# A change to a kernel

A Trainium2 kernel in raw Bass. Each change is traced through the code before it is run; then its result is given, and at the end why.

## The inputs

From the reference program:

~~~python
D_MODEL = 1024
BATCH = 1
SEQ = 512
DEPTH = 1
HGRN_KDIM = 128
HGRN_VDIM = 128
HGRN_HEADS = D_MODEL // HGRN_KDIM
HGRN_WIDTH = HGRN_HEADS * HGRN_KDIM
GLA_CHUNK = 64
SG_CHUNK = 128
SG_GROUP_CH = 128
SG_GROUPS = D_MODEL // SG_GROUP_CH
SG_WIDTH = SG_GROUPS * SG_GROUP_CH
IN_SPLITS = (HGRN_WIDTH, HGRN_WIDTH, HGRN_WIDTH, HGRN_WIDTH, HGRN_WIDTH,
             SG_WIDTH, SG_WIDTH, SG_WIDTH, D_MODEL, D_MODEL)
IN_WIDTH = 5 * HGRN_WIDTH + 3 * SG_WIDTH + 2 * D_MODEL
RMS_EPS = 1e-6
LN_EPS = 1e-5
LB_FLOOR = 1e-20
CHUNK = 64
MIX_WIDTH = D_MODEL
POOL_WIDTH = MIX_WIDTH // 2
POOL_WINDOWS = (2, 4, 8, 16)
POOL_GROUP = POOL_WIDTH // len(POOL_WINDOWS)
ATTN_HEADS = 8
HEAD_DIM = (MIX_WIDTH - POOL_WIDTH) // ATTN_HEADS
ATTN_WIDTH = ATTN_HEADS * HEAD_DIM
IDX_HEADS = 8
IDX_DIM = 64
TOPK_MAX = 256
Q_BLOCK = 128
ROPE_THETA = 10000.0
MEM_TOKENS = 256
MEM_HEADS = 4
MEM_HEAD_DIM = 128
MEM_WIDTH = MEM_HEADS * MEM_HEAD_DIM
N_GROUPS = 4
EXPERTS_PER_GROUP = 8
def setup_inputs(seed=0):
    out = dict(first_inputs(seed))
    for name, value in second_inputs(seed + 1).items():
        if name != "x":
            out[name + "_2"] = value
    return out
def setup_inputs(seed=0):
    import zlib
    import numpy as np
    out = dict(_drawn_inputs(seed))
    spreads = {}
    factors = {'ln_b': 3.783,
     'q_norm_2': 5.612,
     'k_norm_2': 4.76,
     'idx_k_norm_2': 3.475,
     'xattn_norm_2': 5.247,
     'mem_norm_2': 4.311,
     'xattn_q_norm_2': 5.267,
     'xattn_k_norm_2': 7.776,
     'router_group_b_2': 19.16,
     'router_expert_b_2': 35.247,
     'ffn_norm_2': 8.0}
    for name, (base, spread) in spreads.items():
        noise = np.random.default_rng([zlib.crc32(name.encode()), seed]).standard_normal(out[name].shape)
        drawn = base * np.exp(spread * noise) if base else spread * noise
        out[name] = __import__('jax').numpy.asarray(drawn.astype(out[name].dtype))
    for name, factor in factors.items():
        out[name] = (out[name] * factor).astype(out[name].dtype)
    return out
~~~

## The kernel

This version passes the check below. Parts that the changes do not touch are left out, as marked.

~~~python
from contextlib import ExitStack
import numpy as np
import concourse.bass as bass
from concourse import mybir
ALU = mybir.AluOpType
ACT = mybir.ActivationFunctionType
AX_X = mybir.AxisListType.X
F32 = mybir.dt.float32
I32 = mybir.dt.int32
P = 128
T = 512
D = 1024
# ... lines 13 to 25 left out
EXPERTS = 32
EPG = 8
CAP = 64
PAIRS = EXPERTS // 2
SLOT_ROUNDS = T // CAP
# ... lines 31 to 71 left out
    slot, before = UG_SLOT[unit]
# ... lines 73 to 75 left out
class Chain:
# ... lines 77 to 82 left out
    def restart(self):
        self.eng.wait_ge(self.sem, self.n)
        self.eng.sem_clear(self.sem)
        self.n = 0
# ... lines 87 to 226 left out
def gla_stage(core, yaT, vg, uT, gT):
# ... lines 228 to 230 left out
    with ExitStack() as ctx:
# ... lines 232 to 276 left out
        with nc.Block() as block:
# ... lines 278 to 456 left out
            def _(act):
# ... lines 458 to 476 left out
                chain.restart()
                for i in range(HEADS - 1):
# ... lines 479 to 500 left out
                    chain.restart()
# ... lines 502 to 625 left out
            def _(dve):
# ... lines 627 to 645 left out
                chain.restart()
# ... lines 647 to 649 left out
                chain.restart()
# ... lines 651 to 653 left out
                chain.restart()
                for i in range(1, HEADS - 1):
# ... lines 656 to 659 left out
                    chain.restart()
# ... lines 661 to 959 left out
def rope_stage(core, name, tiles, norm, dst, first, J, base=0, z=None, ahead=()):
    nc, dram, hT = core.nc, core.dram, core.hT
    turns = tiles // J
    with ExitStack() as ctx:
# ... lines 964 to 973 left out
        with nc.Block() as block:
            @block.sync
            def _(sp):
                if turns > 1:
                    with sp.Fori(0, turns - 1) as i:
                        for j in range(J):
                            src = w[bass.ds(sp.snap(i * J + (J + j)), 1)].rearrange("d p c -> p (d c)")
# ... lines 981 to 985 left out
            def _(pe):
                with pe.Fori(0, turns) as i:
# ... lines 988 to 1003 left out
            def _(act):
                chain = Chain(act, ach)
                if norm:
                    nc.scalar.preload_act_table_set(LN_EXP)
                    with act.Fori(0, turns) as i:
# ... lines 1009 to 1018 left out
                        chain.restart()
            @block.vector
            def _(dve):
# ... lines 1022 to 1024 left out
                with dve.Fori(0, turns) as i:
# ... lines 1026 to 1034 left out
                    for j in range(J):
                        o = flat(dst[:, bass.ds(dve.snap(i * J + (first + j)), 1)])
# ... lines 1037 to 1043 left out
                    chain.restart()
# ... lines 1045 to 1261 left out
def attention_stage(core, name, qT, kT, v, y, tiles, dh, scale, widths, bias):
# ... lines 1263 to 1267 left out
    with ExitStack() as ctx:
# ... lines 1269 to 1277 left out
        qk, s_done, nm_done, p_done, t_done, t_out, o_done, y_out, dch = (core.sem(name + n) for n in (
            "qk", "s_done", "negmax", "probs", "turned", "turned_out", "o_done", "y_out", "dve_chain"))
        with nc.Block() as block:
            @block.tensor
            def _(pe):
# ... lines 1283 to 1299 left out
                def values(i, u, vcol):
# ... lines 1301 to 1303 left out
                    pe.wait_ge(y_out, i * U + (u + 1))
# ... lines 1305 to 1308 left out
                with pe.Fori(0, tiles // E) as i:
                    vcol = [pe.snap(i * (E * P) + n * dh) for n in range(E * HH)]
# ... lines 1311 to 1319 left out
            def _(act):
# ... lines 1321 to 1333 left out
                with act.Fori(0, tiles // E) as i:
# ... lines 1335 to 1340 left out
            def _(dve):
# ... lines 1342 to 1354 left out
                def store(i, u, ycol):
# ... lines 1356 to 1358 left out
                    nc.vector.tensor_scalar(y[:, b, bass.ds(ycol[e * HH + hh], dh)], pO[:, u % 2, 0:dh], rc[:, u:u + 1], None,
                                            ALU.mult).then_inc(y_out, 1)
                for n, s in enumerate((p_done, t_done, t_out, o_done, y_out)):
                    chain(nc.vector.tensor_copy(core.spare[:, 1:2], core.spare[:, 0:1]))
                    dve.engine_nop().then_inc(s, 2)
                chain.restart()
                with dve.Fori(0, tiles // E) as i:
                    at = [dve.snap(i * E + e) for e in range(E)]
                    ycol = [dve.snap(i * (E * P) + n * dh) for n in range(E * HH)]
# ... lines 1368 to 1380 left out
                    chain.restart()
def sparse_attention_stage(core, qkT, v, bias, yT, first):
# ... lines 1383 to 1386 left out
    with ExitStack() as ctx:
# ... lines 1388 to 1396 left out
        s_done, nm_done, p_done, n_done, t_done, t_out, o_done, y_out, dch = (core.sem("sa_" + n) for n in (
            "scores", "negmax", "probs", "normed", "turned", "turned_out", "o_done", "y_out", "dve_chain"))
        with nc.Block() as block:
            @block.tensor
            def _(pe):
# ... lines 1402 to 1422 left out
                def values(t):
                    pe.wait_ge(t_out, 2 * NB * (t + 1))
                    if t >= 1:
                        pe.wait_ge(y_out, t)
# ... lines 1427 to 1466 left out
            def _(dve):
# ... lines 1468 to 1487 left out
                def store(t):
                    dve.wait_ge(o_done, t + 1)
                    nc.vector.tensor_copy(yT[:, first + t], pO[:]).then_inc(y_out, 1)
# ... lines 1491 to 1554 left out
def moe_front_stage(core, omT, x_rows, gate, most, ix, ixg, hg, hg_in):
# ... lines 1556 to 1558 left out
    UNITS_N = SLOT_ROUNDS * EXPERTS
    h_rows = core.hT[:].rearrange("p k t -> p (k t)").rearrange("p (n d) -> p n d", d=D)
    with ExitStack() as ctx:
# ... lines 1562 to 1566 left out
        before, iota = sb("before", [P, P]), sb("iota", [P, UNITS_N])
# ... lines 1568 to 1590 left out
        with nc.Block() as block:
# ... lines 1592 to 1607 left out
            def _(pe):
# ... lines 1609 to 1645 left out
                for j in range(2 * NB):
                    for x in range(2):
                        units = unit_id[:, j].rearrange("p (u x) -> p u x", x=2)[:, :, x]
                        last = nc.tensor.matmul(pL[CAP * x:CAP * x + CAP, 0:PAIRS], at_slot[:, j], units, start=(j == 0),
# ... lines 1650 to 1652 left out
                for j in range(2 * NB):
                    for x in range(2):
                        units = at_unit[:, j].rearrange("p (u x) -> p u x", x=2)[:, PAIRS:, x]
                        last = nc.tensor.matmul(pR[CAP * x:CAP * x + CAP, PAIRS:P], slot_id[:, j], units, start=(j == 0),
# ... lines 1657 to 1701 left out
            def _(dve):
                chain = Chain(dve, dch)
                def first_max(out, key, x, value, table, where, width):
                    chain(nc.vector.tensor_reduce(value, x, AX_X, ALU.max))
                    chain(nc.vector.tensor_tensor(key, x, value.unsqueeze(2).to_broadcast([P, NB, width]),
# ... lines 1707 to 1762 left out
                def equal(out, n, value):
                    return nc.vector.tensor_tensor(out, iota[:, 0:n].unsqueeze(1).to_broadcast([P, 2 * NB, n]),
                                                   value[:].unsqueeze(2).to_broadcast([P, 2 * NB, n]), ALU.is_equal)
# ... lines 1766 to 1772 left out
                chain(nc.vector.tensor_scalar(ix[:, 0:PAIRS], pL[:, 0:PAIRS], 2.0 * T, None, ALU.add))
                nc.vector.tensor_scalar(ixg[:, 0:PAIRS], ix[:, 0:PAIRS], 1, None, ALU.arith_shift_right).then_inc(ix_ready, 1)
                equal(at_unit, UNITS_N, unit)
                chain(with_id(slot_id[:], at_slot[:], CAP))
                dve.engine_nop().then_inc(spread2, 1)
                dve.wait_ge(expo, 2)
                chain(nc.vector.tensor_reduce(m[:, 3], gx[:], AX_X, ALU.add))
                nc.vector.tensor_tensor(m[:, 5], m[:, 2], m[:, 1], ALU.subtract).then_inc(expo, 1)
                chain(nc.vector.tensor_reduce(m[:, 6, 0:1], pC, AX_X, ALU.max))
                chain(nc.vector.tensor_copy(most[:], m[:, 6, 0:1]))
                dve.wait_ge(expo, 4)
                chain(nc.vector.scalar_tensor_tensor(out=m[:, 4], in0=m[:, 5], scalar=1.0, in1=m[:, 3], op0=ALU.add,
                                                     op1=ALU.mult))
                chain(nc.vector.reciprocal(gate[:, :, 0], m[:, 4]))
                chain(nc.vector.tensor_tensor(gate[:, :, 1], gate[:, :, 0], m[:, 5], ALU.mult))
                dve.wait_ge(listed2, 1)
                chain(nc.vector.tensor_scalar(ix[:, PAIRS:P], pR[:, PAIRS:P], 2.0 * T, None, ALU.add))
                nc.vector.tensor_scalar(ixg[:, PAIRS:P], ix[:, PAIRS:P], 1, None, ALU.arith_shift_right)
    for j in range(KT):
        core.w_n[j] += 16
def experts_stage(core, most, ix, ixg, hg, hg_in):
    nc, dram = core.nc, core.dram
    with ExitStack() as ctx:
        def sb(n, shape, dt=F32):
            return ctx.enter_context(nc.sbuf_tensor("ex_" + n, shape, dt))
        ixc = sb("ix", [P, 7], I32)
        hgT = sb("rowsT", [P, KT, P])
        sa, hid, hidT = sb("silu", [P, 2, FF]), sb("hidden", [P, 2, FF]), sb("hiddenT", [P, 2, FF])
        ys = sb("y", [P, 2, D])
        preset = sb("preset", [P, 16])
        pG = ctx.enter_context(nc.psum_tensor("ex_p_gu", [P, 2, 512], F32))
        pT = ctx.enter_context(nc.psum_tensor("ex_p_T", [P, 2, 512], F32))
        pH = ctx.enter_context(nc.psum_tensor("ex_p_H", [P, 512], F32))
        pY = ctx.enter_context(nc.psum_tensor("ex_p_Y", [P, 2, 512], F32))
        y_out, y_free = [core.sem("y_stored"), core.sem("y_stored")], core.sem("y_free")
        ix_ready, t_done, ta_out, tb_out, gu_done, silu_done, hid_done, th_done, hT_done, d_done, ya, yb = (
            core.sem(n) for n in ("ix_ready", "rows_turned", "turned_a", "turned_b", "gate_up", "silu", "hidden",
                                  "hidden_turned", "hiddenT", "down", "y_a", "y_b"))
        gw, dw = core.gu_in, core.dn_in
        gu = [[core.pair_gu(e, h) for h in range(2)] for e in range(2)]
        dn = [core.pair_dn(e) for e in range(2)]
        dch, ach = core.sem("dve_chain"), core.sem("act_chain")
        with nc.Block() as block:
            @block.sync
            def _(sp):
                def run(r):
                    first, n = r * PAIRS, PAIRS
                    if not isinstance(r, int):
                        sp.wait_ge(gu_done, first)
                        sp.wait_ge(d_done, first)
                        core.first_pairs(sp, None)
                    with sp.Fori(0, n // 2 - 1) as i:
                        for e in range(2):
                            gu_src, dn_src = core.pair_weights(i * 2 + (2 + e))
                            done = sp.snap(i * 2 + (first + e + 1))
                            sp.wait_ge(gu_done, done)
                            core.load_pair_gu(sp, e, gu_src)
                            sp.wait_ge(d_done, done)
                            core.load_pair_dn(sp, e, dn_src)
                run(0)
                with sp.If(sp.value_load(most[0:1, 0:1], min_val=0, max_val=T) > CAP):
                    with sp.Fori(1, SLOT_ROUNDS) as r:
                        run(r)
            @block.gpsimd
            def _(pool):
                def column(src, u):
                    return src[:, u:u + 1] if isinstance(u, int) else src[:, bass.ds(u, 1)]
                def gather(u, e):
                    pool.wait_ge(t_done, u + 1)
                    chain(nc.gpsimd.tensor_copy(ixc[:, e:e + 1], column(ixg, u)))
                    nc.gpsimd.indirect_dma_start(
                        out=hg[:, e, :], out_offset=None, in_=core.h_rows[:],
                        in_offset=bass.IndirectOffsetOnAxis(ap=ixc[:, e:e + 1], axis=0),
                        bounds_check=T - 1, oob_is_err=False).then_inc(hg_in[e], 16)
                def scatter(u, e):
                    own = ixc[:, 2 + e:3 + e]
                    chain(nc.gpsimd.tensor_copy(own, column(ix, u)))
                    pool.wait_ge(ya, u + 2)
                    nc.gpsimd.tensor_tensor(ixc[:, 4:5], own, own, ALU.add)
                    pool.wait_ge(yb, u + 2)
                    nc.gpsimd.tensor_tensor(ixc[:, 5:6], own, own, ALU.add)
# ... lines 1854 to 1880 stand in the diff
            def _(pe):
                def turn(u, e, seq):
                    pe.wait_ge(hg_in[e], seq)
                    pe.wait_ge(ta_out, u + 1)
                    pe.wait_ge(tb_out, u + 1)
                    for k in range(KT):
                        last = nc.tensor.transpose(pT[:, k // 4, (k % 4) * P:(k % 4 + 1) * P],
                                                   hg[:, e, k * P:(k + 1) * P], core.ident[:])
                    last.then_inc(t_done, 1)
                def gate_up(u, e, w):
                    pe.wait_ge(ta_out, u + 2)
                    pe.wait_ge(tb_out, u + 2)
                    pe.wait_ge(hid_done, u + 1)
                    for k in range(KT):
                        if k % 4 == 0:
                            pe.wait_ge(gw[e][k // 4], w)
                        for x in range(2):
                            rows = slice(CAP * x, CAP * x + CAP)
                            last = nc.tensor.matmul(pG[rows, e, :], hgT[:, k, rows], gu[e][k // 4][:, x, k % 4, :],
                                                    start=(k == 0), stop=(k == KT - 1))
                    last.then_inc(gu_done, 1)
                def turn_hidden(u, e):
                    pe.wait_ge(hid_done, u + 3)
                    pe.wait_ge(hT_done, u + 1)
                    for f in range(FF // P):
                        last = nc.tensor.transpose(pH[:, f * P:(f + 1) * P], hid[:, e, f * P:(f + 1) * P],
                                                   core.ident[:])
                    last.then_inc(th_done, 1)
                def down(u, e, w):
                    pe.wait_ge(dw[e], w)
                    pe.wait_ge(hT_done, u + 2)
                    pe.wait_ge(ya, u + 1)
                    pe.wait_ge(yb, u + 1)
                    for half in range(2):
                        for f in range(FF // P):
                            for x in range(2):
                                rows = slice(CAP * x, CAP * x + CAP)
                                last = nc.tensor.matmul(pY[rows, half, :], hidT[:, e, f * P + CAP * x:f * P + CAP * x + CAP],
                                                        dn[e][:, x, f, half * 512:half * 512 + 512], start=(f == 0),
                                                        stop=(f == FF // P - 1))
                    last.then_inc(d_done, 1)
                def run(r):
                    first, n = r * PAIRS, PAIRS
                    h = r * (PAIRS // 2)
                    gate_up(first, 0, 16 * (h + 1))
                    turn(first + 1, 1, 16 * (h + 1))
                    turn_hidden(first, 0)
                    with pe.Fori(0, n // 2 - 1) as i:
                        u = pe.snap(i * 2 + (first + 1))
                        w = pe.snap(i * 16 + 16 * (h + 1))
                        gate_up(u, 1, w)
                        turn(u + 1, 0, w + 16)
                        down(u - 1, 0, w)
                        turn_hidden(u, 1)
                        gate_up(u + 1, 0, w + 16)
                        turn(u + 2, 1, w + 16)
                        down(u, 1, w)
                        turn_hidden(u + 1, 0)
                    u, w = first + n - 1, 16 * (h + n // 2)
                    gate_up(u, 1, w)
                    turn(u + 1, 0, w + 16)
                    down(u - 1, 0, w)
                    turn_hidden(u, 1)
                    down(u, 1, w)
                turn(0, 0, 16)
                run(0)
                with pe.If(pe.value_load(most[0:1, 0:1], min_val=0, max_val=T) > CAP):
                    with pe.Fori(1, SLOT_ROUNDS) as r:
                        run(r)
            @block.scalar
            def _(act):
                def silu(u, e):
                    act.wait_ge(gu_done, u + 1)
                    act.wait_ge(hid_done, u + 1)
                    nc.scalar.activation(sa[:, e], pG[:, e, 0:FF], ACT.Silu).then_inc(silu_done, 1)
                def copy_y(u, e):
                    act.wait_ge(d_done, u + 1)
                    act.wait_ge(y_free, u + 1)
                    nc.scalar.copy(ys[:, e, 0:512], pY[:, 0, :]).then_inc(ya, 1)
                def run(r):
                    first, n = r * PAIRS, PAIRS
                    silu(first, 0)
                    with act.Fori(0, n // 2 - 1) as i:
                        u = act.snap(i * 2 + (first + 1))
# ... lines 1965 to 1973 left out
                with act.If(act.value_load(most[0:1, 0:1], min_val=0, max_val=T) > CAP):
                    with act.Fori(1, SLOT_ROUNDS) as r:
                        run(r)
            @block.vector
            def _(dve):
                chain = Chain(dve, dch)
                def copy_rows(u):
                    dve.wait_ge(t_done, u + 3)
                    if not (isinstance(u, int) and u == 0):
# ... lines 1983 to 1987 left out
                def hidden(u, e):
                    dve.wait_ge(silu_done, u + 1)
                    if not (isinstance(u, int) and u == 0):
# ... lines 1991 to 1995 left out
                def copy_y(u, e):
                    dve.wait_ge(d_done, u + 1)
                    dve.wait_ge(y_free, u + 1)
                    nc.vector.tensor_copy(ys[:, e, 512:1024], pY[:, 1, :]).then_inc(yb, 1)
                def run(r):
                    first, n = r * PAIRS, PAIRS
# ... lines 2002 to 2004 left out
                    with dve.Fori(0, n // 2 - 1) as i:
                        u = dve.snap(i * 2 + (first + 1))
# ... lines 2007 to 2020 left out
                for j, (s, n) in enumerate(((ta_out, 1), (tb_out, 1), (t_done, 2), (hid_done, 2), (hT_done, 1), (ya, 1),
                                            (yb, 1), (y_free, 2))):
# ... lines 2023 to 2025 left out
                with dve.If(dve.value_load(most[0:1, 0:1], min_val=0, max_val=T) > CAP):
                    with dve.Fori(1, SLOT_ROUNDS) as r:
# ... lines 2028 to 2150 left out
def layout(inputs):
# ... lines 2152 to 2180 left out
    arr["w_gu"] = np.ascontiguousarray(gu.reshape(PAIRS, 2, 2, KT // 2, P, 2 * FF).transpose(0, 4, 2, 1, 3, 5)).reshape(
        PAIRS, P, 2, -1)
    arr["w_dn"] = np.ascontiguousarray(dw.reshape(PAIRS, 2, FF // P, P, D).transpose(0, 3, 1, 2, 4)).reshape(PAIRS, P, -1)
# ... lines 2184 to 2195 left out
def shape_constants():
# ... lines 2197 to 2226 left out
    extra["moe_iota"] = np.ascontiguousarray(np.broadcast_to(np.arange(SLOT_ROUNDS * EXPERTS, dtype=np.float32),
                                                             (P, SLOT_ROUNDS * EXPERTS)))
# ... lines 2229 to 2241 left out
~~~

## The check

Each version is built for the chip and then run in the instruction-level simulator with its race detector on. The run must end, and the outputs must be finite and agree with the reference within bounds. A version can fail by a data race, a semaphore race, a deadlock, NaN or inf, wrong values, a read of memory that it has not written, or a refusal by the build. The simulator fills memory that was never written with NaN and refuses most reads of bytes that still belong to an earlier tile.

## Change 1, to the kernel above

~~~diff
--- before.py
+++ after.py
@@ -1854,27 +1854,43 @@
                     nc.gpsimd.indirect_dma_start(
                         out=core.Y[:], out_offset=bass.IndirectOffsetOnAxis(ap=ixc[:, 2 + e:3 + e], axis=0),
                         in_=ys[:, e, :], in_offset=None, bounds_check=2 * T - 1, oob_is_err=False).then_inc(y_out[e], 16)
+                def y_is_out(e, value):
+                    pool.wait_ge(y_out[e], value)
+                    nc.gpsimd.tensor_tensor(ixc[:, 6:7], ixc[:, 2 + e:3 + e], ixc[:, 2 + e:3 + e], ALU.add).then_inc(y_free, 1)
                 def run(r):
                     first, n = r * PAIRS, PAIRS
-                    with pool.Fori(0, n // 2) as i:
-                        for e in range(2):
-                            u = pool.snap(i * 2 + (first + e))
-                            gather(u + 3, 1 - e)
-                            scatter(u, e)
-                            pool.wait_ge(y_out[e], i * 16 + 16 * (r * (n // 2) + 1))
-                            nc.gpsimd.tensor_tensor(ixc[:, 6:7], ixc[:, 2 + e:3 + e], ixc[:, 2 + e:3 + e],
-                                                    ALU.add).then_inc(y_free, 1)
+                    h = r * (n // 2)
+                    gather(first + 3, 1)
+                    scatter(first, 0)
+                    if not isinstance(r, int):
+                        y_is_out(1, h * 16)
+                    with pool.Fori(0, n // 2 - 1) as i:
+                        u = pool.snap(i * 2 + (first + 1))
+                        out = pool.snap(i * 16 + 16 * (h + 1))
+                        gather(u + 3, 0)
+                        scatter(u, 1)
+                        y_is_out(0, out)
+                        gather(u + 4, 1)
+                        scatter(u + 1, 0)
+                        y_is_out(1, out)
                         chain.restart()
+                    u = first + n - 1
+                    gather(u + 3, 0)
+                    scatter(u, 1)
+                    y_is_out(0, (h + n // 2) * 16)
+                    chain.restart()
                 chain = Chain(pool, ix_ready)
                 gather(1, 1)
                 gather(2, 0)
                 chain.restart()
                 run(0)
+                pool.wait_ge(y_out[1], 16 * (PAIRS // 2))
                 for e in range(2):
                     pool.wait_ge(hg_in[e], 16 * (PAIRS // 2 + 2 - e))
                 with pool.If(pool.value_load(most[0:1, 0:1], min_val=0, max_val=T) > CAP):
                     with pool.Fori(1, SLOT_ROUNDS) as r:
                         run(r)
+                    pool.wait_ge(y_out[1], 16 * (SLOT_ROUNDS * PAIRS // 2))
                     for e in range(2):
                         pool.wait_ge(hg_in[e], 16 * (SLOT_ROUNDS * PAIRS // 2 + 2 - e))
             @block.tensor
~~~

### Trace

1. The diff, hunk by hunk.
   - A new helper `y_is_out(e, value)` waits on `y_out[e]`, then runs a GpSimd add from `ixc[:, 2+e]` into `ixc[:, 6]` that increments `y_free`.
   - `run(r)` no longer has 8 trips of (gather, scatter, wait, release) for e = 0, 1. A head of `gather(first + 3, 1)` and `scatter(first, 0)` is peeled off, with `y_is_out(1, h * 16)` when r is a register.
   - The loop now has `n // 2 - 1` = 7 trips, each with two gathers, two scatters and two releases, then `chain.restart()`.
   - A tail follows: gather, scatter, `y_is_out(0, ...)`, `chain.restart()`.
   - After `run(0)`, and after the overflow loop, a wait on `y_out[1]` is added.
   - Touched: `ixc`, `hg`, `ys`, `core.Y`, and semaphores `t_done`, `ya`, `yb`, `hg_in`, `y_out`, `y_free`, `ix_ready` (the chain).

2. Operands of the helper. The add runs on GpSimd with `ixc` operands, all I32 in SBUF; it was there before with the same columns. It touches no PSUM. Legal.

3. Do the releases come in the order that `copy_y` expects? `copy_y(u, e)` waits `y_free >= u + 1`, and `y_free` is preset to 2. Unit u therefore needs u - 1 releases, the last being that of unit u - 2.
   - Trip i = 0: u = 1, `out` = 16. `scatter(1, 1)`, then `y_is_out(0, 16)` releases unit 0 (y_free 3); `scatter(2, 0)`, then `y_is_out(1, 16)` releases unit 1 (y_free 4).
   - Trip i = 3: u = 7, `out` = 64. `y_is_out(0, 64)` is the fourth even scatter, unit 6; `y_is_out(1, 64)` is unit 7.
   - Trip i = 6: u = 13, `out` = 112: units 12 and 13.
   - Tail: u = 15, `y_is_out(0, 128)` releases unit 14. Unit 15 is left to `y_is_out(1, 128)` of the next run, with h = 8.

   The total is 15 releases in `run(0)`, then 16 per later run. Counts agree.

4. Can two scatters be in flight on one `y_out[e]`? `scatter(2, 0)` follows `y_is_out(0, 16)`; `scatter(3, 1)` follows `y_is_out(1, 16)`; tail `scatter(15, 1)` follows `y_is_out(1, 112)`. Each parity has one outstanding DMA, which meets the Trainium skill's rule of one semaphore per in-flight slot. The same order protects `ixc[:, 2]` and `ixc[:, 3]` from being rewritten while a scatter reads them.

5. Is `ixc[:, e]` rewritten while a gather still reads its indices? `gather(4, 0)` waits `t_done >= 5`. With preset 2 that means turns 0, 1 and 2 are done, and `turn(2, 0)` itself waits for `hg_in[0] >= 32`, the full count of `gather(2, 0)`. So the older DMA has landed, and `hg[:, 0]` has been read.

6. Does the longer look-ahead make a cycle between engines on the first trip? In PE order: `turn(0)`, `gate_up(0)`, `turn(1)`, `turn_hidden(0)`, then in its loop `gate_up(1)`, `turn(2)`, `down(0)`.
   - `gather(3, 1)` needs `t_done >= 4`, that is `turn(1)`.
   - `scatter(0, 0)` needs `ya, yb >= 2`, that is `copy_y(0)` after `down(0)`; `turn(2)` in front of it needs `gather(2, 0)`, already issued.
   - `gather(4, 0)` needs `turn(2)`.
   - `scatter(1, 1)` needs `down(1)`, behind `turn(3)`, which needs `gather(3, 1)`, already issued.
   - `gather(5, 1)` needs `turn(3)`.
   - `scatter(2, 0)` needs `down(2)` in PE trip 2, behind `turn(4)`, which needs `gather(4, 0)`, issued.

   No cycle here.

7. The chain. `restart` is printed: `self.eng.wait_ge(self.sem, self.n)`, `self.eng.sem_clear(self.sem)`, `self.n = 0`. `n` is a Python count held while the code is traced, and the semaphore is live. The call's body is left out, but `restart` waiting for `n` and then clearing shows that `n` is the number of increments since the last clear; and `gather` depends on the call waiting for its copy before the DMA reads `ixc[:, e:e + 1]`. Each call therefore raises the semaphore by one and waits for the new `n`.

8. Question: is `n` zero where the traced loop body begins? Before `run(0)`, `gather(1, 1)` and `gather(2, 0)` take n to 2 and `chain.restart()` clears it. Then the new head runs `gather(first + 3, 1)`, with `chain(nc.gpsimd.tensor_copy(ixc[:, e:e + 1], column(ixg, u)))`, so n = 1; and `scatter(first, 0)`, with `chain(nc.gpsimd.tensor_copy(own, column(ix, u)))`, so n = 2. Nothing restarts between that and `with pool.Fori(0, n // 2 - 1) as i:`. The body is traced at n = 2.

9. The body's constants follow. `gather(u + 3, 0)` waits 3, `scatter(u, 1)` waits 4, `gather(u + 4, 1)` waits 5, `scatter(u + 1, 0)` waits 6, and the restart waits 6 and clears to 0. `Fori` is a device loop (the index is turned into registers by `pool.snap`), so these constants are the same on all 7 trips.

10. Run by hand.
    - Trip 0: `ix_ready` enters at 2 and goes 3, 4, 5, 6; every wait is met; cleared to 0.
    - Trip 1: u = 3. `gather(6, 0)` waits `t_done >= 7`, met by `turn(4)`. Its copy raises `ix_ready` from 0 to 1. The wait asks for 3.

    Can anything else raise it? In this stage the printed uses of `ix_ready` are the chain alone; the GpSimd queue stands at this wait, so it issues no further copy. The wait is never met.

11. Is this the case in the code before? There the loop began right after `chain.restart()` with n = 0, four chained copies reached 4, and the closing restart returned to 0, so entry and exit agreed on every trip. The peeled head breaks that agreement: the loop is entered at 2 and re-entered at 0.

12. What the other engines do. `gather(6, 0)` never issues its DMA, so PE's `turn(6, 0)` waits on `hg_in[0] >= 64` for ever. ScalarE and VectorE starve behind it. The tail and the overflow runs are never reached; their own counts (tail n 0 to 2, then restart) are consistent. The added `y_out[1]` wait for 128 matches 8 odd scatters.

13. Weighing. No data race or bad operand was found on the path before the stall. The chain mismatch is certain on every schedule, in `run(0)`, at the second trip of the GpSimd loop, whatever the routing counts. The version is expected to hang with GpSimd waiting for `ix_ready >= 3` while the semaphore holds 1.

Verdict before the run: it deadlocks (chance of passing: 4 in 100).

### Result

The version deadlocked.

~~~text
DeadlockException: Deadlock detected!
simulate(): machine quiescent with 5 timeline(s) still parked — deadlock:
  Core 0: PL waits for an instruction of its own.
  The program has branches, so an instruction said to be still to come may never run.
  Core 0: PL is stuck at I-7855 (RegisterMove, just before kernel.py:1843): ix_ready_191 (Sem157) is 1 and must be >= 3. PL I-7846 (TensorCopy, kernel.py:1842) adds 1 on each pass of its loop, and PL is stuck in that loop at I-7855; 13 more instructions would add to it.
  Core 0: SP is stuck at I-9008 (FusedRegOps, just before kernel.py:151): down_200 (Sem202) is 4 and must be >= 5. PE I-8227 (Matmult, kernel.py:1934) adds 1 on each pass of its loop, and PE is stuck in that loop at I-8205; 7 more instructions would add to it.
  Core 0: PE is stuck at I-8205 (EventSemaphore, just before kernel.py:1903): rows_in_0 (Sem152) is 48 and must be >= 64. PL I-7856 (DMACopy, kernel.py:1843) adds 16 on each pass of its loop, and PL is stuck in that loop at I-7855; 3 more instructions would add to it.
  Core 0: DVE is stuck at I-8755 (EventSemaphore, just before kernel.py:2002): rows_turned_192 (Sem156) is 8 and must be >= 9. PE I-8213 (Matmult, kernel.py:1903) adds 1 on each pass of its loop, and PE is stuck in that loop at I-8205; 6 more instructions would add to it.
  Core 0: ACT is stuck at I-8630 (EventSemaphore, just before kernel.py:1975): down_200 (Sem202) is 4 and must be >= 5. PE I-8227 (Matmult, kernel.py:1934) adds 1 on each pass of its loop, and PE is stuck in that loop at I-8205; 7 more instructions would add to it.
~~~

## Trying a fix

Step 10 found this fault: `ix_ready` "is 1 and must be >= 3" is the second trip's `gather(6, 0)`, waiting with the constant that step 9 derives. The stalled `rows_in_0`, 48 of 64, is its missing DMA. The head's two counts must be cleared before `pool.Fori`.

~~~diff
--- before.py
+++ after.py
@@ -1865,4 +1865,5 @@
                     if not isinstance(r, int):
                         y_is_out(1, h * 16)
+                    chain.restart()
                     with pool.Fori(0, n // 2 - 1) as i:
                         u = pool.snap(i * 2 + (first + 1))
~~~

The restart sits outside the branch, so every run enters the loop with count and semaphore at 0; four copies reach 4 and the closing restart returns to 0. It waits only for the two copies that the head already awaited, so it adds no new cycle. The tail and the overflow runs also balance. The remaining risk is a race in later trips or in overflow rounds that the stall hid; the counts of `y_out` and `y_free` agree. Chance of passing: 92 in 100.

The patched version passed the check.

The pass confirms that the hang is gone on the path that the check took; the patched version was not run on a chip, and the run does not show whether an overflow run was taken. The patch cures the fault and keeps the peeled head and the delayed releases. It adds no order, since the head's two chained copies were already awaited. The tail needs no mending: its own restart follows its two copies.

## Why change 1 failed

The rule is that a count fixed while the body is traced has to equal what the live semaphore holds at the loop's entry and at its back edge. It comes from the printed `restart` and the message. Before the change, the loop stood directly behind a restart, so both were 0. A chip would hang too, by the code: GpSimd itself is the only printed source of the missing increments (not run).

The trace in hindsight. The forecast before the run was right, by the real cause; steps 8 to 10 decided it. The message prints the stall of the second trip; the waits of 4 to 6 follow from the code. One clause of step 12 is false: it calls the overflow runs' own counts consistent, but each overflow run would execute the same peeled head and enter the same loop at 2, so it has the same mismatch; only the tail's count is consistent. Step 6 puts `down(2)` in "PE trip 2"; counted from zero, as steps 3 and 10 count, it is trip 1, and nothing rests on that. Step 7 inferred the body of the chain's call, which is left out; the message's values bear it out. The pass of the patched version supports the counts of steps 3 to 6 on the path that the check takes; whether that includes the overflow runs is not shown.

To carry over. When counted calls are put in front of a device loop, as by peeling iterations off it, and its waits are constants counted during tracing while its body ends by clearing the semaphore, check that the count at loop entry equals the count at the back edge.
